# A change to a kernel

A Trainium2 kernel in Tile. Each change is traced through the code before it is run; then its result is given, and at the end why.

## The inputs

From the reference program:

~~~python
D_MODEL = 1024
BATCH = 1
SEQ = 256
DEPTH = 2
HEAD_DIM = 64
ROPE_DIM = HEAD_DIM // 4
ROPE_THETA = 500000.0
RMS_EPS = 1e-6
Q_BLOCK = 128
NEG_INF = -1e30
POS_BIG = 1e30
MOBA_HEADS = 6
MOBA_BLOCK = 256
MOBA_TOPK = 3
NSA_HEADS = 4
NSA_CMP_LEN = 32
NSA_CMP_STRIDE = 16
NSA_CMP_HIDDEN = 4 * HEAD_DIM
NSA_SLC_BLOCK = 64
NSA_SLC_TOPN = 16
NSA_WINDOW = 512
FOX_HEADS = 6
N_BRANCH = 3
MOBA_W = MOBA_HEADS * HEAD_DIM
NSA_W = NSA_HEADS * HEAD_DIM
FOX_W = FOX_HEADS * HEAD_DIM
IN_SPLITS = (MOBA_W,) * 4 + (NSA_W,) + (HEAD_DIM,) * 6 + (3 * NSA_HEADS, NSA_W) + (FOX_W,) * 3 + (FOX_HEADS, FOX_W, N_BRANCH * D_MODEL)
IN_COLS = sum(IN_SPLITS)
ATTN_SCALE = HEAD_DIM ** -0.5
kernel_name = "hybrid_moba_nsa_fox_gated"
_drawn_inputs = setup_inputs
def setup_inputs(seed: int = 0) -> dict:
    key = jax.random.key(seed)
    ks = jax.random.split(key, 16)
    f32 = jnp.float32
    def nrm(k, shape, scale):
        return jax.random.normal(k, shape, f32) * scale
    cmp_in = NSA_CMP_LEN * HEAD_DIM
    return {
        'x': nrm(ks[0], (BATCH, SEQ, D_MODEL), 1.0),
        'norm_g': 1.0 + nrm(ks[1], (DEPTH, D_MODEL), 0.02),
        'w_in': nrm(ks[2], (DEPTH, D_MODEL, IN_COLS), D_MODEL ** -0.5),
        'b_f': 3.0 + nrm(ks[3], (DEPTH, FOX_HEADS), 0.5),
        'b_gate': nrm(ks[4], (DEPTH, N_BRANCH * D_MODEL), 0.01),
        'moba_qk_g': 1.0 + nrm(ks[5], (DEPTH, 2, HEAD_DIM), 0.02),
        'nsa_q_g': 1.0 + nrm(ks[6], (DEPTH, HEAD_DIM), 0.02),
        'nsa_k_g': 1.0 + nrm(ks[7], (DEPTH, 3, HEAD_DIM), 0.02),
        'fox_qk_g': 1.0 + nrm(ks[8], (DEPTH, 2, HEAD_DIM), 0.02),
        'cmp_pe': nrm(ks[9], (DEPTH, 2, NSA_CMP_LEN, HEAD_DIM), 0.1),
        'cmp_w1': nrm(ks[10], (DEPTH, 2, cmp_in, NSA_CMP_HIDDEN), cmp_in ** -0.5),
        'cmp_w2': nrm(ks[11], (DEPTH, 2, NSA_CMP_HIDDEN, HEAD_DIM), NSA_CMP_HIDDEN ** -0.5),
        'w_up_moba': nrm(ks[12], (DEPTH, MOBA_W, D_MODEL), MOBA_W ** -0.5),
        'w_up_nsa': nrm(ks[13], (DEPTH, NSA_W, D_MODEL), NSA_W ** -0.5),
        'w_up_fox': nrm(ks[14], (DEPTH, FOX_W, D_MODEL), FOX_W ** -0.5),
        'w_out': nrm(ks[15], (DEPTH, D_MODEL, D_MODEL), D_MODEL ** -0.5),
    }
def setup_inputs(seed=0):
    import zlib
    import numpy as np
    out = dict(_drawn_inputs(seed))
    spreads = {}
    factors = {'norm_g': 6.865,
     'b_gate': 8.0,
     'moba_qk_g': 8.0,
     'nsa_q_g': 8.0,
     'nsa_k_g': 8.0,
     'fox_qk_g': 8.0,
     'cmp_pe': 4.179}
    for name, (base, spread) in spreads.items():
        noise = np.random.default_rng([zlib.crc32(name.encode()), seed]).standard_normal(out[name].shape)
        drawn = base * np.exp(spread * noise) if base else spread * noise
        out[name] = __import__('jax').numpy.asarray(drawn.astype(out[name].dtype))
    for name, factor in factors.items():
        out[name] = (out[name] * factor).astype(out[name].dtype)
    return out
~~~

## The kernel

This version passes the check below. Parts that the changes do not touch are left out, as marked.

~~~python
from contextlib import ExitStack
import numpy as np
import concourse.bass as bass
import concourse.tile as tile
from concourse import mybir
from concourse._compat import with_exitstack
F32 = mybir.dt.float32
F32R = mybir.dt.float32r
AF = mybir.ActivationFunctionType
ALU = mybir.AluOpType
AX = mybir.AxisListType
PSUM = bass.MemoryType.PSUM
S, D, L, HD = 256, 1024, 2, 64
KD = D // 128
NT = S // 128
EPS = 1e-6
THETA = 500000.0
SCALE = HD ** -0.5
MH, NH, FH = 6, 4, 6
CL, CS, CH = 32, 16, 256
NCMP = (S - CL) // CS + 1
NEG = -1e30
BIG = 3e38
C_MQ, C_MK, C_MV, C_MZ = 0, 384, 768, 1152
C_NQ, C_KW = 1536, 2048
C_FQ, C_FK, C_FV, C_FF = 2444, 2828, 3212, 3596
C_GL = 3986
K_TRI, K_MASK, K_CMASK, K_CM01 = 0, 128, 384, 448
K_COS, K_SIN, K_CROPE, K_SEL, K_E = 512, 544, 576, 608, 640
K_GCOL, K_PET, K_W2, K_END = 648, 664, 728, 1240
R_G, R_BF, R_NC, R_END = 0, 256, 268, 396
def shape_tables():
    t = np.arange(S)
    inv = (np.float32(THETA) ** (-np.arange(0, 16, 2, dtype=np.float32) / np.float32(16))).astype(np.float32)
    def rope(pos):
        ang = (pos.astype(np.float32)[:, None] * inv[None, :]).astype(np.float32).astype(np.float64)
        c, s = np.cos(ang), np.sin(ang)
        return (np.concatenate([c, c], 1).astype(np.float32),
                np.concatenate([-s, s], 1).astype(np.float32))
# ... lines 40 to 55 left out
    for kv in range(2):
        for part in range(2):
            for j in range(NCMP):
                k[(kv * 2 + part) * 16 + j, K_SEL + kv * NCMP + j] = 1.0
    for h in range(FH):
        k[h::32, K_E + h] = 1.0
    return k
def lay_out(inputs):
    big = ("x", "w_in", "b_gate", "cmp_w1", "w_up_moba", "w_up_nsa", "w_up_fox", "w_out")
    a = {n: np.ascontiguousarray(inputs[n]) for n in big}
    a["first"] = np.concatenate([np.eye(128, dtype=np.float32), inputs["norm_g"].reshape(L * KD, 128).T], 1)
    gains = np.concatenate([inputs[n].reshape(-1, HD) for n in ("moba_qk_g", "nsa_q_g", "nsa_k_g", "fox_qk_g")], 0)
    a["small"] = np.concatenate([
# ... lines 69 to 76 left out
def trunk(ctx, tc, x, w_in, b_gate, cmp_w1, w_up_moba, w_up_nsa, w_up_fox, w_out, first_d, small_d, row_d, out):
    nc = tc.nc
    V, A, G, T = nc.vector, nc.scalar, nc.gpsimd, nc.tensor
    HEADS, STAG, SECOND, LAG_S, LAG_P, LAG_B, PV = 2, 2.0, 2.0, 3.5, 2.0, 3.0, 0.1
    ctx.enter_context(tc.manual_schedule(engines={mybir.EngineType.PE}))
    const = ctx.enter_context(tc.tile_pool(name="const", bufs=1))
    lay = ctx.enter_context(tc.tile_pool(name="lay", bufs=1))
    pgs = ctx.enter_context(tc.tile_pool(name="pgs", bufs=18))
    wst = ctx.enter_context(tc.tile_pool(name="wst", bufs=3))
    wsp = ctx.enter_context(tc.tile_pool(name="wsp", bufs=6))
    wk = ctx.enter_context(tc.tile_pool(name="wk", bufs=2))
    sm = ctx.enter_context(tc.tile_pool(name="sm", bufs=2))
    pacc = ctx.enter_context(tc.tile_pool(name="pacc", bufs=4, space=PSUM))
    pat = ctx.enter_context(tc.tile_pool(name="pat", bufs=3, space=PSUM))
    po = ctx.enter_context(tc.tile_pool(name="po", bufs=1, space=PSUM))
    first = const.tile([128, 144], F32, name="first")
    nc.sync.dma_start(first, first_d)
    ident, ngc = first[:, 0:128], first[:, 128:144]
    xs = [const.tile([128, D], F32, name=f"x{t}") for t in range(NT)]
    def load_x(t):
        for h in range(2):
            c = slice(h * 512, h * 512 + 512)
            nc.sync.dma_start(xs[t][:, c], x[0, t * 128:(t + 1) * 128, c])
    load_x(0)
    tabs = const.tile([128, K_END], F32, name="tabs")
    row = const.tile([128, R_END], F32, name="row")
    ones1 = const.tile([128, 128], F32, name="ones1")
    zer = const.tile([128, 1], F32, name="zer")
    gcol = tabs[:, K_GCOL:K_GCOL + 16]
    peT = tabs[:, K_PET:K_PET + L * CL].rearrange("p (l i) -> p l i", l=L)
    w2s = tabs[:, K_W2:K_END].rearrange("p (l v c d) -> p l v c d", l=L, v=2, c=2)
# ... lines 108 to 110 left out
    selr = const.tile([128, FH], F32R, name="selr")
    cpos = const.tile([128, S], F32R, name="cpos")
    cneg = const.tile([128, S], F32R, name="cneg")
    tri = tabs[:, K_TRI:K_TRI + 128]
    def bcast(src, off, *dims):
        return bass.AP(tensor=src.tensor, offset=src.offset + off, ap=[list(d) for d in dims])
    def small_loads():
        nc.sync.dma_start(tabs[:, K_COS:K_W2], small_d[:, K_COS:K_W2])
        nc.sync.dma_start(row, bcast(row_d, 0, (0, 128), (1, R_END)))
    def later_loads():
        nc.sync.dma_start(tabs[:, 0:K_COS], small_d[:, 0:K_COS])
        nc.sync.dma_start(tabs[:, K_W2:K_END], small_d[:, K_W2:K_END])
    def gain_row(key, l):
        base, step = {"mq": (0, 2), "mk": (1, 2), "nq": (4, 1), "nc": (6, 3), "ns": (7, 3),
                      "nw": (8, 3), "fq": (12, 2), "fk": (13, 2)}[key]
        return base + l * step
    def late_consts():
        V.memset(ones1, 1.0)
        G.memset(zer, 0.0)
        for s in (0, 64):
            V.memset(gcol[s:s + 16, 0:12], 1.0)
        G.tensor_copy(selr, tabs[:, K_E:K_E + FH])
    def zero_csums():
        G.tensor_copy(cpos, zer.to_broadcast([128, S]))
        G.tensor_copy(cneg, zer.to_broadcast([128, S]))
    nosync = mybir.DependencyInfo(mybir.DependencyClass.NoSync, mybir.DependencyReason.DATA)
    def after(i, others):
        for o in others:
            tc.add_manual_dep(i.ins, o.ins.name, nosync, reason="one table set after the other")
    clock = [0.0]
    running, waiting = [], []
    last_head = [-100.0]
    def unit(gen, deps=(), lag=1.5, limit=None):
        u = {"gen": gen, "deps": list(deps), "lag": lag, "limit": limit, "at": 0.0, "done": None}
        waiting.append(u)
        return u
    def advance(u):
        try:
            u["at"] = clock[0] + next(u["gen"])
        except StopIteration:
            u["done"] = clock[0]
            running.remove(u)
    def tick(us):
        clock[0] += us
        for u in list(running):
            if u["at"] <= clock[0]:
                advance(u)
        held = False
        for u in list(waiting):
            if u["limit"] and held:
                continue
            if any(d["done"] is None or d["done"] + u["lag"] > clock[0] for d in u["deps"]):
                held = held or u["limit"] is not None
                continue
            if u["limit"]:
                if sum(r["limit"] is not None for r in running) >= u["limit"] or clock[0] < last_head[0] + STAG:
                    held = True
                    continue
                last_head[0] = clock[0]
            waiting.remove(u)
            running.append(u)
            advance(u)
    def finish(*us):
        while any(u["done"] is None for u in us):
            tick(0.25)
    AHEAD = 6
    tiles = []
    used = [0]
    def chunk(blocks, n):
        out_ = []
        for block in blocks:
            kk = max(b for _, b, _ in block)
            st = {"block": block, "n": n, "kk": kk}
            m = 1024 // n
            for k in range(0, kk, m):
                w_ = {"st": st, "k": k, "m": min(m, kk - k), "at": len(tiles)}
                tiles.append(w_)
                out_ += [(w_, i) for i in range(w_["m"])]
        return out_
    def split(w_):
        st = w_["st"]
        n, kk = st["n"], st["kk"]
        if "t" not in st:
            st["t"] = wst.tile([128, 2048], F32, name="st")
            v = st["t"][:, 0:kk * n].rearrange("p (k n) -> p k n", n=n)
            for a, b, src in st["block"]:
                if isinstance(src, tuple):
                    for r, s_ in src:
                        nc.sync.dma_start(v[r, a:b], s_)
                else:
                    nc.sync.dma_start(v[:, a:b], src)
        c = w_["m"] * n
        sv = st["t"][:, w_["k"] * n:w_["k"] * n + c]
        wh = wsp.tile([128, 1024], F32R, name="wh")
        wl = wsp.tile([128, 1024], F32R, name="wl")
        w_["h"], w_["l"] = wh[:, 0:c], wl[:, 0:c]
        m = n if w_["at"] == 0 else c
        for i in range(0, c, m):
            h = w_["h"][:, i:i + m]
            A.activation(h, sv[:, i:i + m], AF.Copy)
            V.tensor_tensor(w_["l"][:, i:i + m], sv[:, i:i + m], h.bitcast(F32), op=ALU.subtract)
    def prefetch(to):
        while used[0] < min(to, len(tiles)):
            split(tiles[used[0]])
            used[0] += 1
    def part(p, oldest=None):
        w_, i = p
        prefetch((w_ if oldest is None else oldest[0])["at"] + AHEAD)
        n = w_["st"]["n"]
        return w_["h"][:, i * n:(i + 1) * n], w_["l"][:, i * n:(i + 1) * n]
    def rows_of(w, k0, k1, c0, n):
        return w[k0 * 128:k1 * 128, c0:c0 + n].rearrange("(k p) n -> p k n", p=128)
    def cols(w, c0, n):
        return chunk([[(0, 4, rows_of(w, 0, 4, c0, n))], [(0, 4, rows_of(w, 4, 8, c0, n))]], n)
    def mm3(ps, sh, sl, wh, wl, first, last):
        T.matmul(ps, sh, wh, start=first, stop=False)
        T.matmul(ps, sh, wl, start=False, stop=False)
        T.matmul(ps, sl, wh, start=False, stop=last)
    def new_acc():
        return [pacc.tile([128, 512], F32, name="acc") for _ in range(NT)]
    def dense(ps, act, parts, n, half=0, ks=None, order=None, oldest=None):
        whole = ks is not None or len(parts) == KD
        ks = list(ks) if ks is not None else [half * 4 + i for i in range(len(parts))]
        for i, t in order or [(i, t) for i in range(len(parts)) for t in range(NT)]:
            h, lo = part(parts[i], oldest and (oldest if t < NT - 1 else parts[i]))
            k = ks[i]
            first = i == 0 if whole else k == 0
            last = i == len(parts) - 1 if whole else k == KD - 1
            mm3(ps[t][:, 0:n], act[t][0][:, k, :], act[t][1][:, k, :], h, lo, first, last)
            tick(3 * n * 0.00042)
    def rsqrt(dst, src, mul, shape, pre=()):
        def tile_(nm):
            a = sm.tile([128, 16], F32, name=nm)[0:shape[0]]
            if len(shape) == 3:
                return a.rearrange("p (a b) -> p a b", a=shape[1])[:, :, 0:shape[2]]
            return a[:, 0:shape[1]]
        v, y, a = tile_("rs_v"), tile_("rs_y"), tile_("rs_a")
        V.tensor_scalar(v, src, mul, EPS, op0=ALU.mult, op1=ALU.add)
        after(A.activation(y, v, AF.Ln), pre)
        A.activation(y, y, AF.Exp, scale=-0.5)
        V.scalar_tensor_tensor(a, v, -0.5, y, op0=ALU.mult, op1=ALU.mult)
        V.tensor_tensor(a, a, y, op=ALU.mult)
        V.scalar_tensor_tensor(dst, a, 1.5, y, op0=ALU.add, op1=ALU.mult)
    def new_T():
        return [(pgs.tile([128, KD, 128], F32R, name="hT", tag="page"),
                 pgs.tile([128, KD, 128], F32R, name="lT", tag="page")) for _ in range(NT)]
    def transpose_split(dst, k0, blocks, gains=None, eng=V):
        n = len(blocks)
        h, lo = dst[0][:, k0:k0 + n, :], dst[1][:, k0:k0 + n, :]
        ps = pat.tile([128, 512], F32, name="at")
        p3 = ps[:, 0:n * 128].rearrange("p (k c) -> p k c", k=n)
        for k in range(n):
            T.transpose(p3[:, k, :], blocks[k], ident)
        if gains is not None:
            f = wk.tile([128, 4, 128], F32, name="tmp", bufs=4)[:, 0:n]
# ... lines 266 to 268 left out
        eng.tensor_tensor(lo, p3, h.bitcast(F32), op=ALU.subtract)
    def blocks_of(a, k0, n):
        return [a[:, k * 128:(k + 1) * 128] for k in range(k0, k0 + n)]
    state = {"sigs": []}
    turn = [0, 0, 0.0]
    def layer(l):
        w = w_in[l]
        sh = {}
        exps, sigs = [], []
        def begin():
            sh["pre"] = A.preload_act_table_set("natural_log_exp_and_others")
            after(sh["pre"], state["sigs"])
            sh["om"] = [pgs.tile([128, D], F32, name=f"om{i}", tag="page") for i in range(NT)]
            sh["ssq"] = sm.tile([128, NT], F32, name="ssq")
            sh["hT"] = new_T()
            sh["z"] = [pgs.tile([128, D], F32, name=f"z{t}", tag="page") for t in range(NT)]
        def start(t):
            yield 1.2 if l else 0
            for g in range(2):
                transpose_split(sh["hT"][t], g * 4, blocks_of(xs[t], g * 4, 4),
                                ngc[:, l * KD + g * 4:l * KD + g * 4 + 4], G if l == 0 and t == 0 else V)
                yield 0.1
        def start_r():
            for t in range(NT):
                A.activation(sh["om"][t], xs[t], AF.Square, accum_out=sh["ssq"][:, t:t + 1])
            sh["r"] = lay.tile([128, NT], F32, name="rt")
            rsqrt(sh["r"], sh["ssq"], 1.0 / D, (128, NT), [sh["pre"]])
        def rope_tables():
            sh["rtab"] = {}
            for key in ("nq", "ns", "nw", "mq", "mk"):
                g = gbc[:, gain_row(key, l), :]
                rt = lay.tile([128, NT, 2, 16], F32, name="rtab_" + key)
# ... lines 301 to 303 left out
                G.tensor_tensor(rt[:, :, 1, 0:8], sv[:, :, 0:8],
                                g[:, None, 8:16].to_broadcast([128, NT, 8]), op=ALU.mult)
                G.tensor_tensor(rt[:, :, 1, 8:16], sv[:, :, 8:16],
                                g[:, None, 0:8].to_broadcast([128, NT, 8]), op=ALU.mult)
                sh["rtab"][key] = rt
        def evac(ps, t, col, n, dst):
            A.activation(dst, ps[t][:, col:col + n], AF.Copy, scale=sh["r"][:, t:t + 1])
        def sumsq(ss, ps, t, col, nh, h0=0):
            sq = wk.tile([128, 384], F32, name="sq", bufs=1)[:, 0:nh * HD]
            A.activation(sq, ps[t][:, col:col + nh * HD], AF.Square, scale=sh["r"][:, t:t + 1])
            V.tensor_reduce(ss[:, t, h0:h0 + nh], sq.rearrange("p (h d) -> p h d", d=HD), axis=AX.X, op=ALU.add)
        def head_factors(ss, nh):
            rr = sm.tile([128, NT, 8], F32, name="rr")[:, :, 0:nh]
            rsqrt(rr, ss[:, :, 0:nh], 1.0 / HD, (128, NT, nh))
            V.tensor_tensor(rr, rr, sh["r"][:, :, None].to_broadcast([128, NT, nh]), op=ALU.mult)
            return rr
        def rope(q, key, t, nh):
            tab = sh["rtab"][key]
            a = wk.tile([128, 6, 16], F32, name="rp_a")[:, 0:nh]
            b = wk.tile([128, 6, 16], F32, name="rp_b")[:, 0:nh]
            G.tensor_tensor(a, q[:, :, 0:16], tab[:, t, 0, :][:, None, :].to_broadcast([128, nh, 16]), op=ALU.mult)
            G.tensor_tensor(b[:, :, 0:8], q[:, :, 8:16],
                            tab[:, t, 1, 0:8][:, None, :].to_broadcast([128, nh, 8]), op=ALU.mult)
            G.tensor_tensor(b[:, :, 8:16], q[:, :, 0:8],
                            tab[:, t, 1, 8:16][:, None, :].to_broadcast([128, nh, 8]), op=ALU.mult)
            G.tensor_tensor(q[:, :, 0:16], a, b, op=ALU.add)
        def to_cols(q, dst, t, pairs, key):
            ps = pat.tile([128, 512], F32, name="at")
            p3 = ps[:, 0:pairs * 128].rearrange("p (k c) -> p k c", k=pairs)
            qf = q.rearrange("p h d -> p (h d)")
            for k in range(pairs):
                T.transpose(p3[:, k, :], qf[:, k * 128:(k + 1) * 128], ident)
            gr = gain_row(key, l)
            A.activation(dst[:, :, t * 128:(t + 1) * 128], p3, AF.Copy, scale=gcol[:, gr:gr + 1])
        def heads_scaled(ps, rr, col, nh, key):
            res = []
            for t in range(NT):
                q = wk.tile([128, 6, HD], F32, name="qn", bufs=4)[:, 0:nh]
                res.append(q)
                V.tensor_tensor(q, ps[t][:, col:col + nh * HD].rearrange("p (h d) -> p h d", d=HD),
                                rr[:, t, 0:nh][:, :, None].to_broadcast([128, nh, HD]), op=ALU.mult)
                if key in sh["rtab"]:
                    rope(q, key, t, nh)
            return res
        def shared_scaled(ps, col, rr, i, key):
            res = []
            for t in range(NT):
                q = wk.tile([128, 6, HD], F32, name="qn", bufs=4)[:, 0:2]
                res.append(q)
                V.tensor_scalar(q, ps[t][:, col:col + HD][:, None, :].to_broadcast([128, 2, HD]),
                                rr[:, t, i:i + 1], None, op0=ALU.mult)
                rope(q, key, t, 2)
            return res
        def new_ss():
            return sm.tile([128, NT, 8], F32, name="ss")
        def qk_post(key):
            ps = sh["ps_" + key]
            sh["T_" + key] = pgs.tile([128, 3, S], F32, name="qkT", tag="page")
            ss = new_ss()
            for t in range(NT):
                sumsq(ss, ps, t, 0, 6)
            qs = heads_scaled(ps, head_factors(ss, 6), 0, 6, key)
            yield 9.0
            for t in range(NT):
                to_cols(qs[t], sh["T_" + key], t, 3, key)
                yield 0.2
        def v_post(key):
            ps = sh["ps_" + key]
            sh[key] = pgs.tile([128, NT, 384], F32, name="v", tag="page")
            for t in range(NT):
                evac(ps, t, 0, 384, sh[key][:, t, :])
            yield 0
        def attend(qT, kTf, vf, h, bank, hb, rsum, bias=False):
            lo = (h % 2) * HD
            wait = in_turn()
            ps = pat.tile([128, 512], F32, name="at")
            p = wk.tile([128, 384], F32, name="p", bufs=4)
            pt = wk.tile([128, 384], F32, name="pt", bufs=3)
            keys = [(t, 128 * (t + 1), ps[:, t * 128:t * 128 + 128 * (t + 1)]) for t in range(NT)]
            for t, nk, sp in keys:
                qs = slice(t * 128, (t + 1) * 128)
                T.matmul(sp, qT[lo:lo + HD, h // 2, qs], kTf(lo)[:, 0:nk], start=True, stop=not bias)
                if bias:
                    r = slice(lo, lo + 38)
                    T.matmul(sp, selr[r, h:h + 1].to_broadcast([38, 128]), cneg[r, 0:nk], start=False, stop=False)
                    T.matmul(sp, cpos[r, qs], selr[r, h:h + 1].to_broadcast([38, nk]), start=False, stop=True)
                if t < NT - 1:
                    yield None
            for t, nk, sp in keys:
                u = p[:, t * 128:t * 128 + nk]
                nm = sm.tile([128, 1], F32, name="nm", bufs=4)
                V.tensor_tensor_reduce(out=u, in0=sp, in1=tabs[:, K_MASK + 256 - nk:K_MASK + 256],
                                       scale=-SCALE, scalar=BIG, op0=ALU.add, op1=ALU.min, accum_out=nm)
                exps.append(A.activation(u, u, AF.Exp, bias=nm, scale=-1.0,
                                         accum_out=rsum[:, t, hb:hb + 1]))
            yield LAG_S
            pts = pat.tile([128, 512], F32, name="at")
            for s in range(3):
                T.transpose(pts[:, s * 128:(s + 1) * 128], p[:, s * 128:(s + 1) * 128], ident)
            V.tensor_copy(pt, pts[:, 0:384])
            yield LAG_P
            yield from wait(hb == 0)
            bank = bank()
            T.matmul(bank[:, 0, hb, :], pt[:, 0:128], vf(0), start=True, stop=True)
            yield PV
            T.matmul(bank[:, 1, hb, :], pt[:, 128:256], vf(0), start=True, stop=False)
            yield PV
            T.matmul(bank[:, 1, hb, :], pt[:, 256:384], vf(1), start=False, stop=True)
            turn[1] += 1
        def new_bank(nh):
            b = po.tile([128, 512], F32, name="o")
            return b[:, 0:NT * nh * HD].rearrange("p (t h d) -> p t h d", t=NT, h=nh)
        def in_turn():
            me = turn[0]
            turn[0] += 1
            def wait(first):
                while turn[1] != me or (first and clock[0] < turn[2]):
                    yield 0.2
            return wait
        def group(nh, head, close):
            g = {}
            def bank():
                if "bank" not in g:
                    g["bank"] = new_bank(nh)
                return g["bank"]
            def run(i):
                if i == 0:
                    g["rsum"] = sm.tile([128, NT, 4], F32, name="rsum")[:, :, 0:nh]
                yield from head(i, bank, g["rsum"])
                if i == nh - 1:
                    close(g["bank"], g["rsum"])
                    turn[2] = clock[0] + LAG_B
            return [run(i) for i in range(nh)]
        def pairs(heads, deps):
            def both(hs):
                due = {}
                while len(due) < len(hs):
                    for i, h in enumerate(hs):
                        if i not in due:
                            lag = next(h)
                            if lag is not None:
                                due[i] = clock[0] + lag + i * SECOND
                while due:
                    i = min(due, key=due.get)
                    yield max(0.0, due[i] - clock[0])
                    try:
                        due[i] = clock[0] + next(hs[i])
                    except StopIteration:
                        del due[i]
            return [unit(both(heads[i:i + 2]), deps, 1.5, HEADS) for i in range(0, len(heads), 2)]
        def heads3(q, k, v, g, zc, bias):
            def head(h3, bank, rsum):
                h = g * 3 + h3
                return attend(sh["T_" + q], lambda lo: sh["T_" + k][lo:lo + HD, h // 2, :],
                              lambda kt: sh[v][:, kt, h * HD:(h + 1) * HD], h, bank, h3, rsum, bias)
            def close(bank, rsum):
                V.reciprocal(rsum, rsum)
                for t in range(NT):
                    V.tensor_tensor(sh["om"][t][:, zc + g * 192:zc + g * 192 + 192].rearrange("p (h d) -> p h d", d=HD),
                                    bank[:, t], rsum[:, t, :, None].to_broadcast([128, 3, HD]), op=ALU.mult)
            return group(3, head, close)
        def gated(bank, rsum, b, first=False):
            V.reciprocal(rsum, rsum)
            V.tensor_tensor(rsum, rsum, sh["ng"].rearrange("p t (h b) -> p t h b", b=3)[:, :, :, b], op=ALU.mult)
            for t in range(NT):
                o = sh["om"][t][:, 384:640].rearrange("p (h d) -> p h d", d=HD)
                g = rsum[:, t, :, None].to_broadcast([128, NH, HD])
                if first:
                    V.tensor_tensor(o, bank[:, t], g, op=ALU.mult)
                else:
                    tmp = wk.tile([128, 512], F32, name="tmp", bufs=4)
                    o1 = tmp[:, 0:256].rearrange("p (h d) -> p h d", d=HD)
                    V.tensor_tensor(o1, bank[:, t], g, op=ALU.mult)
                    G.tensor_tensor(o, o, o1, op=ALU.add)
        def nsa_heads(b, v):
            def head(h, bank, rsum):
                return attend(sh["nqT"], lambda lo: sh["kT2"][lo:lo + HD, b, :], lambda kt: sh[v][:, kt, :],
                              h, bank, h, rsum)
            return group(4, head, lambda bank, rsum: gated(bank, rsum, b + 1, b == 0))
        def post_a():
            ps = sh["ps_a"]
            sh["nqT"] = lay.tile([128, 2, S], F32, name="nqT")
            sh["kT2"] = lay.tile([128, 2, S], F32, name="kT2")
            sh["kv"] = lay.tile([128, NT, 128], F32, name="kv")
            sh["vsl"] = lay.tile([128, NT, HD], F32, name="vsl")
            ss = new_ss()
            for t in range(NT):
                evac(ps, t, 256, 128, sh["kv"][:, t, :])
                sumsq(ss, ps, t, 0, 4)
                sumsq(ss, ps, t, 384, 1, h0=4)
                evac(ps, t, 448, HD, sh["vsl"][:, t, :])
            rr = head_factors(ss, 5)
            qs = heads_scaled(ps, rr, 0, 4, "nq")
            ks = shared_scaled(ps, 384, rr, 4, "ns")
            yield 10.0
            for t in range(NT):
                to_cols(qs[t], sh["nqT"], t, 2, "nq")
                yield 0.2
            yield 3.0
            for t in range(NT):
                to_cols(ks[t], sh["kT2"][:, 0:1], t, 1, "ns")
                yield 0.2
        def post_b():
            ps = sh["ps_b"]
            sh["vw"] = lay.tile([128, NT, HD], F32, name="vw")
            sh["ng"] = lay.tile([128, NT, 12], F32, name="ng")
            ss = new_ss()
            for t in range(NT):
                sumsq(ss, ps, t, 0, 1)
                evac(ps, t, 64, HD, sh["vw"][:, t, :])
                evac(ps, t, 128, 12, sh["ng"][:, t, :])
                evac(ps, t, 140, 256, sh["z"][t][:, 384:640])
            ks = shared_scaled(ps, 0, head_factors(ss, 1), 0, "nw")
            ng = sh["ng"]
            A.activation(ng, ng, AF.Exp, scale=-1.0)
            V.tensor_scalar(ng, ng, 1.0, None, op0=ALU.add)
            V.reciprocal(ng, ng)
            yield 8.0
            for t in range(NT):
                to_cols(ks[t], sh["kT2"][:, 1:2], t, 1, "nw")
                yield 0.2
        def cmp_tokens():
            Z = sh["Z"]
            yield 2.0
            ps = pat.tile([128, 512], F32, name="at")
            for t in range(NT):
                T.transpose(ps[:, t * 128:(t + 1) * 128], sh["kv"][:, t, :], ident)
            for v in range(2):
                zf = wk.tile([128, 16, 16], F32, name="zf", bufs=1)
                V.tensor_tensor(zf, ps[:, 0:S].rearrange("p (a b) -> p a b", b=16),
                                peT[:, l, v * 16:v * 16 + 16][:, None, :].to_broadcast([128, 16, 16]), op=ALU.add)
                for kv in range(2):
                    r = slice(kv * 64, kv * 64 + 64)
                    zh = Z[v][r, :, 2 * kv, :].rearrange("p o b -> p b o")
                    zl = Z[v][r, :, 2 * kv + 1, :].rearrange("p o b -> p b o")
                    A.activation(zh, zf[r], AF.Copy)
                    V.tensor_tensor(zl, zf[r], zh.bitcast(F32), op=ALU.subtract)
        def cmp_zeros():
            sh["Z"] = [pgs.tile([128, 16, 4, 16], F32R, name=f"Z{v}", tag="page") for v in range(2)]
            for z_ in sh["Z"]:
                for r, k in ((slice(0, 64), 2), (slice(64, 128), 0)):
                    G.tensor_copy(z_[r, :, k:k + 2, :], zer[r][:, :, None, None].to_broadcast([64, 16, 2, 16]))
        def load_w1(i):
            src = tuple((slice(kv * 64, kv * 64 + 64),
                         cmp_w1[l, kv, i * 8 * HD:(i + 1) * 8 * HD, :].rearrange("(i d) n -> d i n", d=HD))
                        for kv in range(2))
            return chunk([[(0, 8, src)]], CH)
        def mm_w1(b, ps):
            if b == 0:
                sh["U"] = po.tile([128, 512], F32, name="o")
            U = sh["U"][0:63, 0:CH]
# ... lines 555 to 563 left out
        def cmp_post():
            Us = wk.tile([64, CH], F32, name="zf", bufs=1)
            A.activation(Us[0:63], sh["U"][0:63, 0:CH], AF.Copy)
            yield 1.8
            ps = pat.tile([128, 512], F32, name="at")
# ... lines 569 to 572 left out
            sg = sm.tile([128, 2, 30], F32, name="sg")
            hs = sm.tile([128, 2, 30], F32, name="hs")
# ... lines 575 to 579 left out
            ps = pat.tile([128, 512], F32, name="at")
# ... lines 581 to 584 left out
            kc = sm.tile([16, 2, HD], F32, name="kc")[0:NCMP]
            vc = sm.tile([16, HD], F32, name="vc")[0:NCMP]
            ssc = sm.tile([16, 1], F32, name="ssc")[0:NCMP]
            rsc = sm.tile([16, 1], F32, name="rsc")[0:NCMP]
            jk = sm.tile([16, HD], F32, name="jk")[0:NCMP]
# ... lines 590 to 594 left out
            ra = sm.tile([16, 2, 16], F32, name="ra")[0:NCMP]
            rb = sm.tile([16, 2, 16], F32, name="rb")[0:NCMP]
# ... lines 597 to 601 left out
            kcb = lay.tile([128, 2, 32], F32, name="kcb")
            vcb = lay.tile([128, 4, HD], F32, name="vcb")
# ... lines 604 to 608 left out
            ps = pat.tile([128, 512], F32, name="at")
# ... lines 610 to 613 left out
        def cmp_heads():
            wait = in_turn()
            wc = lay.tile([128, NT, 4], F32, name="wc")
            ucs, pcs = [], []
            for t in range(NT):
                ps = pat.tile([128, 512], F32, name="at")
# ... lines 620 to 623 left out
                uc = wk.tile([128, 4, 32], F32, name="uc")
                mc = sm.tile([128, 4], F32, name="mc")
# ... lines 626 to 635 left out
            for t in range(NT):
                pt = pat.tile([128, 512], F32, name="at")
                T.transpose(pt[:, 0:128], ucs[t].rearrange("p h j -> p (h j)"), ident)
                pc = wk.tile([128, 128], F32, name="pc")
                V.tensor_copy(pc, pt[:, 0:128])
                pcs.append(pc)
            yield LAG_P
            yield from wait(True)
            turn[1] += 1
            bank = new_bank(4)
# ... lines 646 to 650 left out
        def fz_post():
            ps = sh["ps_fz"]
            xf = sm.tile([128, NT, FH], F32, name="xf")
            mn = sm.tile([128, NT, FH], F32, name="mn")
            e = sm.tile([128, NT, FH], F32, name="e")
            d = sm.tile([128, NT, FH], F32, name="d")
            y = sm.tile([128, NT, FH], F32, name="y")
# ... lines 658 to 660 left out
            V.tensor_scalar(mn, xf, 0.0, None, op0=ALU.min)
            V.scalar_tensor_tensor(e, mn, 2.0, xf, op0=ALU.mult, op1=ALU.subtract)
            exps.append(A.activation(e, e, AF.Exp))
            for t in range(NT):
                evac(ps, t, FH, 384, sh["z"][t][:, 640:1024])
            V.tensor_scalar(d, e, 2.0, None, op0=ALU.add)
            V.reciprocal(d, d)
# ... lines 668 to 673 left out
            V.tensor_tensor(y, y, e, op=ALU.mult)
            V.tensor_tensor(y, mn, y, op=ALU.subtract)
            yield 8.0
            ps = pat.tile([128, 512], F32, name="at")
            T.matmul(ps[0:FH, 0:128], y[:, 0, :], tri, start=True, stop=True)
            T.matmul(ps[0:FH, 128:256], y[:, 0, :], ones1, start=True, stop=False)
            T.matmul(ps[0:FH, 128:256], y[:, 1, :], tri, start=False, stop=True)
            cs = sm.tile([FH, S], F32, name="cs", bufs=1)
            A.activation(cs, ps[0:FH, 0:S], AF.Copy, scale=1.0 / SCALE)
            V.tensor_copy(cpos[0:FH], cs)
            hi = cpos[0:FH].bitcast(F32)
            for r in (0, 64):
                if r:
                    A.activation(cpos[r:r + FH], hi, AF.Copy)
                V.tensor_tensor(cpos[r + 32:r + 32 + FH], cs, hi, op=ALU.subtract)
                A.activation(cneg[r:r + FH], hi, AF.Copy, scale=-1.0)
                V.tensor_tensor(cneg[r + 32:r + 32 + FH], hi, cs, op=ALU.subtract)
        def load_gl(c):
            return cols(w, C_GL + c * 512, 512)
        def mm_gl(c, parts):
            bg = wk.tile([128, 512], F32, name="tmp", bufs=4)
            nc.sync.dma_start(bg, bcast(b_gate, l * 3 * D + c * 512, (0, 128), (1, 512)))
            ps = new_acc()
            dense(ps, sh["hT"], parts, 512)
            b, n = divmod(c, 2)
            if c == 0:
                sh["gl"] = [[None] * 3 for _ in range(NT)]
            for t in range(NT):
                if n == 0:
                    sh["gl"][t][b] = pgs.tile([128, D], F32, name=f"gl{t}", tag="page")
                V.scalar_tensor_tensor(sh["gl"][t][b][:, n * 512:(n + 1) * 512], ps[t],
                                       sh["r"][:, t:t + 1], bg, op0=ALU.mult, op1=ALU.add)
        def gate_out(c):
            if c == 0:
                sh["oT"] = new_T()
            for t in range(NT):
                s_ = wk.tile([128, 512], F32, name="tmp", bufs=4)
                zc = sh["z"][t][:, c * 512:(c + 1) * 512]
                oc = sh["om"][t][:, c * 512:(c + 1) * 512]
                i = A.activation(s_, zc, AF.Sigmoid)
                after(i, exps)
                sigs.append(i)
                G.tensor_tensor(zc, zc, s_, op=ALU.mult)
                V.tensor_tensor(oc, oc, zc, op=ALU.mult)
            yield 5.8
            for t in range(NT):
                transpose_split(sh["oT"][t], c * 4, blocks_of(sh["om"][t], c * 4, 4))
                yield 0.2
        def gate_sig(b):
            for t in range(NT):
                i = A.activation(sh["gl"][t][b], sh["gl"][t][b], AF.Sigmoid)
                after(i, exps)
                sigs.append(i)
            yield 0
        def load_up(n):
            c = n * 512
            return chunk([
                [(0, 3, rows_of(w_up_moba[l], 0, 3, c, 512)), (3, 4, rows_of(w_up_nsa[l], 0, 1, c, 512))],
                [(0, 1, rows_of(w_up_nsa[l], 1, 2, c, 512)), (1, 4, rows_of(w_up_fox[l], 0, 3, c, 512))]], 512)
        def mm_up(n, parts):
            if n == 0:
                sh["mg"] = [pgs.tile([128, D], F32, name=f"mg{t}", tag="page") for t in range(NT)]
                sh["mT"] = new_T()
            for b, (k0, k1) in enumerate(((0, 3), (3, 5), (5, 8))):
                ps = new_acc()
                dense(ps, sh["oT"], parts[k0:k1], 512, ks=range(k0, k1))
                for t in range(NT):
# ... lines 741 to 744 left out
                    else:
                        tmp = wk.tile([128, 512], F32, name="tmp", bufs=4)
                        V.tensor_tensor(tmp, ps[t], g, op=ALU.mult)
                        (G if b == 1 else V).tensor_tensor(m, m, tmp, op=ALU.add)
        def merged_T(n):
            yield 3.0
            for t in range(NT):
                transpose_split(sh["mT"][t], n * 4, blocks_of(sh["mg"][t], n * 4, 4))
                yield 0.2
        def load_out():
            wo = w_out[l]
            return [chunk([[(0, 4, rows_of(wo, 4 * kh, 4 * kh + 4, n * 512, 512))]], 512)
                    for kh in range(2) for n in range(2)]
        def mm_out(parts, between):
            acc = [new_acc() for _ in range(2)]
            pieces = {(n, t): [(acc[n][t], 0, 512)] for n in range(2) for t in range(NT)}
            if l == L - 1:
                pieces[1, NT - 1] = [(acc[1][NT - 1], 0, 256), (pat.tile([128, 512], F32, name="at"), 256, 512)]
            def steps(kh, n, t, piece):
                ps, c0, c1 = piece
                for i in range(4):
                    h, lo = part(parts[kh * 2 + n][i], parts[2][0] if kh and not t else None)
                    k = kh * 4 + i
                    mm3(ps[:, 0:c1 - c0], sh["mT"][t][0][:, k, :], sh["mT"][t][1][:, k, :], h[:, c0:c1], lo[:, c0:c1],
                        k == 0, k == KD - 1)
                    tick(3 * (c1 - c0) * 0.00042)
# ... lines 771 to 785 left out
        PROJ = {"a": (C_NQ, 512), "b": (C_KW, 396), "mq": (C_MQ, 384), "mk": (C_MK, 384), "mv": (C_MV, 384),
                "mz": (C_MZ, 384), "fq": (C_FQ, 384), "fk": (C_FK, 384), "fv": (C_FV, 384), "fz": (C_FF, 390)}
        ORDER = ["a0", "a1", "mv0", "mv1", "b0", "w0", "b1", "mq0", "w1", "mq1", "w2", "mz0", "mz1", "w3",
# ... lines 789 to 802 left out
        def mm(o, starts=None):
            name = o[:-1]
            if name == "w":
                return mm_w1(int(o[-1]), parts[o])
            n, h = PROJ[name][1], int(o[-1])
            if h == 0:
                sh["ps_" + name] = new_acc()
            dense(sh["ps_" + name], sh["hT"], parts[o], n, h)
        def mm_first(starts):
            ps = sh["ps_a"] = new_acc()
            for t in range(NT):
                finish(starts[t])
                for h in range(2):
                    dense(ps, sh["hT"], parts[f"a{h}"], 512, h,
                          order=[(i, t) for i in range(4)], oldest=parts["a0"][0])
        def z_post():
            for t in range(NT):
                evac(sh["ps_mz"], t, 0, 384, sh["z"][t][:, 0:384])
            yield 0
# ... lines 822 to 895 left out
    def start(ly, t):
        if t == 0:
            ly["begin"]()
        starts.append(unit(ly["start"](t), starts[-1:], 1.5 if ly is layers[0] else 0.0))
# ... lines 900 to 909 left out
def kernel(**inputs):
    import concourse.bacc as bacc
    from concourse.bass_utils import run_bass_kernel_spmd
    arrays = {f"in_{n}_dram": np.ascontiguousarray(a) for n, a in lay_out(inputs).items()}
    nc = bacc.Bacc("TRN2", target_bir_lowering=False, num_devices=1)
    args = [nc.dram_tensor(n, a.shape, mybir.dt.from_np(a.dtype), kind="ExternalInput").ap()
            for n, a in arrays.items()]
    args.append(nc.dram_tensor("out_0_dram", (1, S, D), F32, kind="ExternalOutput").ap())
    with tile.TileContext(nc) as tc:
        trunk(tc, *args)
    r = run_bass_kernel_spmd(nc, [arrays], core_ids=[0])
    return r.results[0]["out_0_dram"]
~~~

## The check

Each version is built for the chip and then run in the instruction-level simulator with its race detector on. The run must end, and the outputs must be finite and agree with the reference within bounds. A version can fail by a data race, a semaphore race, a deadlock, NaN or inf, wrong values, a read of memory that it has not written, or a refusal by the build. The simulator fills memory that was never written with NaN and refuses most reads of bytes that still belong to an earlier tile. Tile gives a tile its slot at its first write; tiles of one tag take their slots in the order in which the code first writes them, while other ready work may be reordered; a deadlock over slots is found when the kernel is built.

## Change 1, to the kernel above

~~~diff
--- before.py
+++ after.py
@@ -77,13 +77,15 @@
 def trunk(ctx, tc, x, w_in, b_gate, cmp_w1, w_up_moba, w_up_nsa, w_up_fox, w_out, first_d, small_d, row_d, out):
     nc = tc.nc
     V, A, G, T = nc.vector, nc.scalar, nc.gpsimd, nc.tensor
+    AHEAD, PAGES, LAG_K = 4, 11, 4.0
     HEADS, STAG, SECOND, LAG_S, LAG_P, LAG_B, PV = 2, 2.0, 2.0, 3.5, 2.0, 3.0, 0.1
     ctx.enter_context(tc.manual_schedule(engines={mybir.EngineType.PE}))
     const = ctx.enter_context(tc.tile_pool(name="const", bufs=1))
     lay = ctx.enter_context(tc.tile_pool(name="lay", bufs=1))
-    pgs = ctx.enter_context(tc.tile_pool(name="pgs", bufs=18))
+    pgs = ctx.enter_context(tc.tile_pool(name="pgs", bufs=PAGES))
+    qkp = ctx.enter_context(tc.tile_pool(name="qkp", bufs=6))
     wst = ctx.enter_context(tc.tile_pool(name="wst", bufs=3))
-    wsp = ctx.enter_context(tc.tile_pool(name="wsp", bufs=6))
+    wsp = ctx.enter_context(tc.tile_pool(name="wsp", bufs=AHEAD))
     wk = ctx.enter_context(tc.tile_pool(name="wk", bufs=2))
     sm = ctx.enter_context(tc.tile_pool(name="sm", bufs=2))
     pacc = ctx.enter_context(tc.tile_pool(name="pacc", bufs=4, space=PSUM))
@@ -173,7 +175,6 @@
     def finish(*us):
         while any(u["done"] is None for u in us):
             tick(0.25)
-    AHEAD = 6
     tiles = []
     used = [0]
     def chunk(blocks, n):
@@ -327,14 +328,35 @@
             G.tensor_tensor(b[:, :, 8:16], q[:, :, 0:8],
                             tab[:, t, 1, 8:16][:, None, :].to_broadcast([128, nh, 8]), op=ALU.mult)
             G.tensor_tensor(q[:, :, 0:16], a, b, op=ALU.add)
-        def to_cols(q, dst, t, pairs, key):
+        def cols_of(q, pairs, key):
             ps = pat.tile([128, 512], F32, name="at")
             p3 = ps[:, 0:pairs * 128].rearrange("p (k c) -> p k c", k=pairs)
             qf = q.rearrange("p h d -> p (h d)")
             for k in range(pairs):
                 T.transpose(p3[:, k, :], qf[:, k * 128:(k + 1) * 128], ident)
             gr = gain_row(key, l)
-            A.activation(dst[:, :, t * 128:(t + 1) * 128], p3, AF.Copy, scale=gcol[:, gr:gr + 1])
+            return p3, gcol[:, gr:gr + 1]
+        def halves(a, t):
+            v = a[:, :, t * 128:(t + 1) * 128].rearrange("p (k a) c -> p k a c", a=2)
+            return [(slice(i * 64, i * 64 + 64), slice(64 - i * 64, 128 - i * 64), v[:, :, i, :]) for i in range(2)]
+        def q_cols(q, dst, t, pairs, key):
+            p3, g = cols_of(q, pairs, key)
+            for r, o, d in halves(dst, t):
+                A.activation(d[r], p3[r], AF.Copy, scale=g[r])
+                V.scalar_tensor_tensor(d[o], p3[r], g[r], d[r].bitcast(F32), op0=ALU.mult, op1=ALU.subtract)
+            return p3, g
+        def k_cols(k, hi, lo, t, pairs, key):
+            p3, g = cols_of(k, pairs, key)
+            for (r, o, d), (_, _, e) in zip(halves(hi, t), halves(lo, t)):
+                A.activation(d[r], p3[r], AF.Copy, scale=g[r])
+                V.scalar_tensor_tensor(e[r], p3[r], g[r], d[r].bitcast(F32), op0=ALU.mult, op1=ALU.subtract)
+                A.activation(d[o], p3[r], AF.Copy, scale=g[r])
+                G.tensor_copy(e[o], e[r].bitcast(F32))
+        def shared_cols(k, b, t, key):
+            p3, g = cols_of(k, 1, key)
+            d, e = [sh[n][:, b, t * 128:(t + 1) * 128] for n in ("kh2", "kl2")]
+            A.activation(d, p3[:, 0, :], AF.Copy, scale=g)
+            V.scalar_tensor_tensor(e, p3[:, 0, :], g, d.bitcast(F32), op0=ALU.mult, op1=ALU.subtract)
         def heads_scaled(ps, rr, col, nh, key):
             res = []
             for t in range(NT):
@@ -358,14 +380,17 @@
             return sm.tile([128, NT, 8], F32, name="ss")
         def qk_post(key):
             ps = sh["ps_" + key]
-            sh["T_" + key] = pgs.tile([128, 3, S], F32, name="qkT", tag="page")
+            sh["T_" + key] = [qkp.tile([128, 6, S], F32R, name="qkT") for _ in range(1 + (key[1] == "k"))]
             ss = new_ss()
             for t in range(NT):
                 sumsq(ss, ps, t, 0, 6)
             qs = heads_scaled(ps, head_factors(ss, 6), 0, 6, key)
             yield 9.0
             for t in range(NT):
-                to_cols(qs[t], sh["T_" + key], t, 3, key)
+                if key[1] == "k":
+                    k_cols(qs[t], *sh["T_" + key], t, 3, key)
+                else:
+                    q_cols(qs[t], *sh["T_" + key], t, 3, key)
                 yield 0.2
         def v_post(key):
             ps = sh["ps_" + key]
@@ -373,8 +398,7 @@
             for t in range(NT):
                 evac(ps, t, 0, 384, sh[key][:, t, :])
             yield 0
-        def attend(qT, kTf, vf, h, bank, hb, rsum, bias=False):
-            lo = (h % 2) * HD
+        def attend(q, ks, vf, h, bank, hb, rsum, bias=False):
             wait = in_turn()
             ps = pat.tile([128, 512], F32, name="at")
             p = wk.tile([128, 384], F32, name="p", bufs=4)
@@ -382,11 +406,12 @@
             keys = [(t, 128 * (t + 1), ps[:, t * 128:t * 128 + 128 * (t + 1)]) for t in range(NT)]
             for t, nk, sp in keys:
                 qs = slice(t * 128, (t + 1) * 128)
-                T.matmul(sp, qT[lo:lo + HD, h // 2, qs], kTf(lo)[:, 0:nk], start=True, stop=not bias)
+                T.matmul(sp, q[:, qs], ks[0][:, 0:nk], start=True, stop=False)
+                T.matmul(sp, q[:, qs], ks[1][:, 0:nk], start=False, stop=not bias)
                 if bias:
-                    r = slice(lo, lo + 38)
-                    T.matmul(sp, selr[r, h:h + 1].to_broadcast([38, 128]), cneg[r, 0:nk], start=False, stop=False)
-                    T.matmul(sp, cpos[r, qs], selr[r, h:h + 1].to_broadcast([38, nk]), start=False, stop=True)
+                    r = slice(0, 70)
+                    T.matmul(sp, selr[r, h:h + 1].to_broadcast([70, 128]), cneg[r, 0:nk], start=False, stop=False)
+                    T.matmul(sp, cpos[r, qs], selr[r, h:h + 1].to_broadcast([70, nk]), start=False, stop=True)
                 if t < NT - 1:
                     yield None
             for t, nk, sp in keys:
@@ -450,11 +475,11 @@
                         due[i] = clock[0] + next(hs[i])
                     except StopIteration:
                         del due[i]
-            return [unit(both(heads[i:i + 2]), deps, 1.5, HEADS) for i in range(0, len(heads), 2)]
+            return [unit(both(heads[i:i + 2]), deps, LAG_K, HEADS) for i in range(0, len(heads), 2)]
         def heads3(q, k, v, g, zc, bias):
             def head(h3, bank, rsum):
                 h = g * 3 + h3
-                return attend(sh["T_" + q], lambda lo: sh["T_" + k][lo:lo + HD, h // 2, :],
+                return attend(sh["T_" + q][0][:, h, :], [a[:, h, :] for a in sh["T_" + k]],
                               lambda kt: sh[v][:, kt, h * HD:(h + 1) * HD], h, bank, h3, rsum, bias)
             def close(bank, rsum):
                 V.reciprocal(rsum, rsum)
@@ -477,13 +502,15 @@
                     G.tensor_tensor(o, o, o1, op=ALU.add)
         def nsa_heads(b, v):
             def head(h, bank, rsum):
-                return attend(sh["nqT"], lambda lo: sh["kT2"][lo:lo + HD, b, :], lambda kt: sh[v][:, kt, :],
+                return attend(sh["nqs"][:, h, :], [sh[n][:, b, :] for n in ("kh2", "kl2")], lambda kt: sh[v][:, kt, :],
                               h, bank, h, rsum)
             return group(4, head, lambda bank, rsum: gated(bank, rsum, b + 1, b == 0))
         def post_a():
             ps = sh["ps_a"]
             sh["nqT"] = lay.tile([128, 2, S], F32, name="nqT")
-            sh["kT2"] = lay.tile([128, 2, S], F32, name="kT2")
+            sh["nqs"] = lay.tile([128, NH, S], F32R, name="nqs")
+            for n in ("kh2", "kl2"):
+                sh[n] = lay.tile([128, 2, S], F32R, name=n)
             sh["kv"] = lay.tile([128, NT, 128], F32, name="kv")
             sh["vsl"] = lay.tile([128, NT, HD], F32, name="vsl")
             ss = new_ss()
@@ -497,11 +524,12 @@
             ks = shared_scaled(ps, 384, rr, 4, "ns")
             yield 10.0
             for t in range(NT):
-                to_cols(qs[t], sh["nqT"], t, 2, "nq")
+                p3, g = q_cols(qs[t], sh["nqs"], t, 2, "nq")
+                A.activation(sh["nqT"][:, :, t * 128:(t + 1) * 128], p3, AF.Copy, scale=g)
                 yield 0.2
             yield 3.0
             for t in range(NT):
-                to_cols(ks[t], sh["kT2"][:, 0:1], t, 1, "ns")
+                shared_cols(ks[t], 0, t, "ns")
                 yield 0.2
         def post_b():
             ps = sh["ps_b"]
@@ -520,7 +548,7 @@
             V.reciprocal(ng, ng)
             yield 8.0
             for t in range(NT):
-                to_cols(ks[t], sh["kT2"][:, 1:2], t, 1, "nw")
+                shared_cols(ks[t], 1, t, "nw")
                 yield 0.2
         def cmp_tokens():
             Z = sh["Z"]
@@ -682,12 +710,9 @@
             A.activation(cs, ps[0:FH, 0:S], AF.Copy, scale=1.0 / SCALE)
             V.tensor_copy(cpos[0:FH], cs)
             hi = cpos[0:FH].bitcast(F32)
-            for r in (0, 64):
-                if r:
-                    A.activation(cpos[r:r + FH], hi, AF.Copy)
-                V.tensor_tensor(cpos[r + 32:r + 32 + FH], cs, hi, op=ALU.subtract)
-                A.activation(cneg[r:r + FH], hi, AF.Copy, scale=-1.0)
-                V.tensor_tensor(cneg[r + 32:r + 32 + FH], hi, cs, op=ALU.subtract)
+            V.tensor_tensor(cpos[32:32 + FH], cs, hi, op=ALU.subtract)
+            A.activation(cneg[0:FH], hi, AF.Copy, scale=-1.0)
+            V.tensor_tensor(cneg[32:32 + FH], hi, cs, op=ALU.subtract)
         def load_gl(c):
             return cols(w, C_GL + c * 512, 512)
         def mm_gl(c, parts):
~~~

### Trace

1. The diff, hunk by hunk.
- Header: `AHEAD` 6 to 4. Pool `pgs` goes from 18 to `PAGES` = 11 slots, new pool `qkp` has 6, and `wsp` goes from 6 to 4 per tag.
- `to_cols` becomes `cols_of`, `halves`, `q_cols`, `k_cols`, `shared_cols`, which write F32R hi/lo columns.
- `qk_post`: `T_*` becomes one (q) or two (k) `[128, 6, S]` F32R tiles from `qkp`.
- `attend`: two 128-row score matmuls replace one 64-row matmul. The bias rows become 0 to 69.
- `pairs`: lag 1.5 becomes `LAG_K` = 4.0.
- `heads3`, `nsa_heads`: new operands.
- `post_a`, `post_b`: `kT2` goes; `nqs`, `kh2`, `kl2` come; `nqT` stays.
- `fz_post`: the loop over (0, 64) becomes the r = 0 case only.

2. SBUF space, per partition. `pgs` falls by 7 × 4096 = 28672 B. `qkp` adds 6 × 6144 = 36864 B. `wsp` has two tags of 4096 B, so it falls by 2 × 2 × 4096 = 16384 B. `lay` loses `kT2` (2048) and gains `nqs` (4096) and `kh2`, `kl2` (4096), so +6144. The net is −2048 B, so space does not grow.

3. Does `wsp` with 4 slots hold all that is in use? For n = 512, m = 2, so a0 and a1 are two tiles each. `mm_first` passes `oldest=parts["a0"][0]`; `prefetch` then reaches tile index 0 + 4, exclusive, for t = 0: tiles 0 to 3 in 4 slots. For t = 1, `oldest` gives way to the current part, and tile 4 is prefetched only once the code moves to tile 1. `mm_out` uses `parts[2][0]` as oldest, and parts 2 and 3 are again four tiles. `AHEAD` and `bufs` are the same number, so the window fits.

4. Are the query halves right? For i = 0, `r` is 0:64, `o` is 64:128, and `d` has even heads. `A.activation(d[r], p3[r], ...)` writes hi at rows 0:64, and the `scalar_tensor_tensor` writes x·g − hi into rows 64:128. For i = 1 the two swap, for odd heads. Shapes: with pairs = 3, `d[r]` is [64, 3, 128], as is `p3[r]`; with pairs = 2 on `nqs`, [64, 2, 128]. The Vector instruction has one PSUM tensor (`p3`) and one SBUF tensor (`d[r]`), with `g[r]` on the same start partition, so neither the limit of one PSUM tensor nor the quadrant hazard is met.

5. Are the keys right? `k_cols` puts hi in `d[r]` and `d[o]`, lo in `e[r]`, and copies it to `e[o]`. Product with `ks[0]`: (qhi + qlo)·khi; with `ks[1]`: (qhi + qlo)·klo. The sum is the full product for either head parity. The GpSimd copy moves 64 partitions to the other half and has only SBUF operands. Its input comes from VectorE, and Tile puts the wait there. The Trainium skill's GPSIMD page gives each core its own 16 partitions for ordinary work and states no rule for a shifted output, so that copy stays a small open risk. `shared_scaled` doubles the key into 128 columns, so `shared_cols` gets both halves from the transpose.

6. Accumulation flags in `attend`: `start=True, stop=False`, then `start=False, stop=not bias`, then the bias matmuls close with `stop=True`. The t = 0 group (columns 0:128) and the t = 1 group (128:384) share a bank but follow one another on PE, with disjoint columns. The second start clears bits only after the first group is complete.

7. Bias rows. `selr` has ones at h, h+32, h+64 and h+96. With rows 0:70, `cpos` gives hi at h, lo at 32 + h, and row 64 + h. The loop's r = 64 writes are gone, so do rows 64 to 69 hold anything unwritten? `G.tensor_copy(cpos, zer.to_broadcast([128, S]))` and the same for `cneg` fill all 128 rows. Row 64 + h adds zero, and the sum is hi + lo once.

8. `qkp` slots: mq 1, mk 2, fq 1, fk 2 makes 6 for a layer. Layer 1's six reuse slots of layer 0, whose heads end before layer 0's output can exist. No excess there.

9. Pages: 11 slots of 4096 B. Every `tag="page"` tile still left: `om` 2, `hT` 4 (`new_T` makes two per t), `z` 2, `v` 1 each for mv and fv, `Z` 2, `gl` 6 (t × b, allocated at n == 0), `oT` 4, `mg` 2, `mT` 4. Moving four `qkT` tiles out accounts for 18 − 4 = 14 pages, but the constant is 11. Which sets must be live together?

10. Early phase: `om`, `hT`, `z` are 8, `v` makes 9, `Z` 11. That just fits if fv follows w3; the rest of `ORDER` is left out. Next, `mm_gl`: the call order in `run` is left out, so a claim there would rest on guesses. `mm_up` can be judged from printed lines.

11. `mm_up(0)` by hand. Its b loop covers 0, 1, 2 within one ordinary function, and each step's product uses the gates of branch b (lines 741 to 744 are left out, but `V.tensor_tensor(tmp, ps[t], g, op=ALU.mult)` shows `g`). So `sh["gl"][t][2]` must exist by then, hence `mm_gl(4)` came earlier in the code, and all six `gl` pages were first written in code order before `mg`. They are also kept: columns 512:1024 of every one serve `mm_up(1)`. Live: 6.

12. `oT`: `dense(ps, sh["oT"], parts[k0:k1], ...)` reads both t, hi and lo, for k 0 to 7 in n = 0 and again in n = 1. Live: 4, total 10. `mg[0]` takes page 11. `mg[1]` would be page 12.

13. Can PE run on and free a page before `mg[1]` is written? `pacc` has 4 banks. b = 0 takes two of them and b = 1 the other two. b = 2 needs banks that earlier products free; the bank of b = 0, t = 0 is freed once its product goes into `mg[0]`, and that of b = 0, t = 1 is read by the evacuation belonging to `mg[1]`. The PE order is fixed by `manual_schedule`, and `dense` alternates t for each k. The `oT` pages still have readers in b = 2 and in all of `mm_up(1)`; the `gl` pages have readers in `mm_up(1)`.

14. Could the hidden evacuation for b = 0 avoid `mg`? The printed `else` branch adds `tmp` into `m`, so b = 0 must have set `m` first. `m` for t = 1 has to be stored before `mm_up(1)` ends. With 12 pages needed and 11 present, `mg[1]` waits for a release.

15. Weighing. The operands, bias rows and weight window hold up; the GpSimd partition shift is only an open question. The page shortage occurs on every schedule and is found while slots are assigned: `mg[1]` waits for an `oT` or `gl` page, their last readers wait for a bank of `pacc`, and that bank waits for the write of `mg[1]`. The build is expected to report a deadlock.

Verdict before the run: it deadlocks (chance of passing: 4 in 100).

### Result

The version deadlocked.

~~~text
DeadlockException: Deadlock detected!
Tile gl0_2162 (needed by I-2163, InstTensorScalarPtr from kernel.py::729) is waiting for a slot of tag 'page' of pool 'pgs' (bufs=11); all of that tag's slots are held by gl0_1859, gl1_1861, hT_107, hT_109, lT_108, lT_110, om0_104, om1_105, v_1132, z0_111, z1_112.
Tile tmp_2403 (needed by I-2404, InstActivation from kernel.py::738) is waiting for a slot of tag 'tmp' (without tag= or offset=, a tile's tag is its name) of pool 'wk' (bufs=4); all of that tag's slots are held by tmp_1991, tmp_2166, tmp_2304, tmp_2388.
Tile acc_2306 (needed by I-2312, InstMatmult from kernel.py::227) is waiting for a slot of tag 'acc' (without tag= or offset=, a tile's tag is its name) of pool 'pacc' (bufs=4); all of that tag's slots are held by acc_1993, acc_1994, acc_2168, acc_2169.
Tile wh_2329 (needed by I-2331, InstActivation from kernel.py::211) is waiting for a slot of tag 'wh' (without tag= or offset=, a tile's tag is its name) of pool 'wsp' (bufs=4); all of that tag's slots are held by wh_2196, wh_2249, wh_2276, wh_2308.
Tile st_2495 (needed by I-2496, InstDMACopy from kernel.py::202) is waiting for a slot of tag 'st' (without tag= or offset=, a tile's tag is its name) of pool 'wst' (bufs=3); all of that tag's slots are held by st_2327, st_2366, st_2432.
If the tiles on a line above must be live at the same time, raise bufs= for their tag or give some of them another tag.
  line 943, in kernel: with tile.TileContext(nc) as tc:
~~~

## Trying a fix

Step 9 of the trace saw that 11 pages are too few, but the stop comes before `mg`. The message's `pgs` line lists `om` 2, `z` 2, `hT`/`lT` 4, one `v` and `gl0_1859`, `gl1_1861`: 11. `gl0_2162` is the page of `mm_gl(2)`. Its evacuation waits, so `acc_1993`, `acc_1994` stay held beside `acc_2168`, `acc_2169` of `mm_gl(3)`, and `mm_gl(4)` cannot start on PE. The later matmuls read `hT`, and likely the last fox head reads `v`. `PAGES` = 11 set this off. By the count of printed tiles SBUF is nearly full, so three more pages likely do not fit. A repair must supply four slots without space. The second `v` is gone, so the MoBA heads have likely finished, and their three `qkT` slots of 6144 B can take 4096 B gates.

~~~diff
--- before.py
+++ after.py
@@ -726,5 +726,6 @@
             for t in range(NT):
                 if n == 0:
-                    sh["gl"][t][b] = pgs.tile([128, D], F32, name=f"gl{t}", tag="page")
+                    sh["gl"][t][b] = (qkp.tile([128, D], F32, name="qkT") if b else
+                                      pgs.tile([128, D], F32, name=f"gl{t}", tag="page"))
                 V.scalar_tensor_tensor(sh["gl"][t][b][:, n * 512:(n + 1) * 512], ps[t],
                                        sh["r"][:, t:t + 1], bg, op0=ALU.mult, op1=ALU.add)
~~~

Branch 1 joins the three fox tiles in `qkp`, five of six; branch 2 gets the sixth and one that the fox heads release. `mm_gl(5)` has its own banks meanwhile. `oT` can follow on the pages of `v`, `z` and `om`; `mg` and most of `mT` then fit in 11. No space is added. The risks are hidden unit order, `oT` transposes holding `pat` banks while waiting for pages, and a second fault such as the shifted copies. Chance of passing: 72 in 100.

The patched version passed the check.

The pass confirms that four `gl` tiles can take `qkT` slots with `PAGES` kept at 11; it does not confirm the order in the left-out lines that the try guessed at, nor the space total, and the patched version was not run on a chip. "A repair must supply four slots" is unproven: the message shows the stall at the second branch's first tile, and that branch needs two. The patch cures the shortage and gives up the independence of the two pools: a gate tile can now wait for an attention head to release its slot.

## Why change 1 failed

The deciding rule comes from the message and the Tile slot rule: a tile gets its slot at its first write, and a slot returns only after the tile's last access. The write that waited was the one that would have emptied the accumulators, and `manual_schedule` keeps PE in code order, so the readers of the held pages stood behind the matmul that lacked a bank. Before the change, `bufs=18` protected these lines.

On a chip. The build stops while the instructions are being ordered, so no program exists and nothing reaches a chip.

The trace in hindsight. The trace reached the right pool and the right kind of stall, but at a later point than the real one. Step 9 decided it, by setting 11 against the page tiles. Step 15 is false where it says "`mg[1]` waits for an `oT` or `gl` page": the message has a gate tile of the second branch waiting, and no `oT` or `mg` tile holds a page yet. Its closing words, "that bank waits for the write of `mg[1]`", are false for the same reason: the banks `acc_1993` and `acc_1994` wait for the evacuation of `mm_gl(2)`, which begins with the write of `gl0_2162`. Steps 11 and 12 recount correctly (6 + 4 + 2 = 12), but the build stopped before that second shortage; in the patched version four of the six `gl` tiles are outside `pgs`, which leaves 8 of those 12. Step 10 gave up on `mm_gl` because the order in `run` is left out, though the printed `mm_gl` shows two new pages at each branch. Step 5's doubt about the shifted Pool copy closes by the settled rule that the cores are counted from the operand's start partition; the patched version keeps that copy and passes.

To carry over. When a change cuts the slots of a shared tag, add up the live tiles at each phase, not only the last: here activations (4), outputs (2), gate inputs (2), values (1) and the first branch's gates (2) already fill all 11 slots when the second gate branch is first written, while PE order keeps their readers behind it.
